# A change to a kernel

A Trainium2 kernel in raw Bass. Each change is traced through the code before it is run; then its result is given, and at the end why.

## The inputs

From the reference program:

~~~python
D_MODEL = 1024
BATCH = 1
SEQ = 256
DEPTH = 2
MEM_LEN = 256
N_MIXERS = 2
N_LAYERS_A = (DEPTH + 1) // 2
N_LAYERS_B = DEPTH // 2
MEM_HEADS = 4
MEM_HEAD_DIM = 128
MEM_W = MEM_HEADS * MEM_HEAD_DIM
CHUNK = 128
A_WIDTH = D_MODEL
A_GROUPS = 8
A_GROUP_DIM = A_WIDTH // A_GROUPS
MLA_HEADS = 8
Q_LORA = 512
KV_LORA = 256
NOPE_DIM = 128
ROPE_DIM = 64
V_DIM = 128
QK_DIM = NOPE_DIM + ROPE_DIM
ROPE_BASE = 10000.0
Q_BLOCK = 128
N_GROUPS = 4
EXPERTS_PER_GROUP = 8
N_EXPERTS = N_GROUPS * EXPERTS_PER_GROUP
TOP_K = 2
EXPERT_FF = 256
TOKEN_BLOCK = 2048
EPS = 1e-6
N_A_LAYERS = (DEPTH + 1) // 2
N_B_LAYERS = DEPTH // 2
HEAD_DIM = 64
ATTN_SCALE = HEAD_DIM ** -0.5
A_DILATED = ((128, 1), (512, 4), (2048, 16))
A_N_GROUPS = 3
A_HEADS_PER_GROUP = D_MODEL // HEAD_DIM
A_HEADS = A_N_GROUPS * A_HEADS_PER_GROUP
A_GROUP_WIDTH = A_HEADS_PER_GROUP * HEAD_DIM
A_IN_COLS = A_N_GROUPS * 3 * A_GROUP_WIDTH
B_HEADS = D_MODEL // HEAD_DIM
B_WIDTH = B_HEADS * HEAD_DIM
def setup_inputs(seed=0):
    out = dict(first_inputs(seed))
    for name, value in second_inputs(seed + 1).items():
        if name != "x":
            out[name + "_2"] = value
    return out
def setup_inputs(seed=0):
    import zlib
    import numpy as np
    out = dict(_drawn_inputs(seed))
    spreads = {}
    factors = {'mem_norm_g': 3.932,
     'mem_qn_g': 2.844,
     'mem_kn_g': 4.848,
     'b_q_norm_g': 5.319,
     'b_kv_norm_g': 2.891,
     'b_qn_g': 3.58,
     'b_kn_g': 3.843,
     'moe_b_group': 5.043,
     'moe_b_expert': 4.476,
     'b_ada_2': 2.771,
     'norm_mix_2': 8.0,
     'norm_ffn_2': 3.989,
     'rel_bias_2': 4.653,
     'a_q_norm_2': 8.0,
     'a_k_norm_2': 8.0,
     'b_f_bias_2': 41.877,
     'b_q_norm_2': 8.0,
     'b_k_norm_2': 8.0,
     'router_group_b_2': 8.0,
     'router_expert_b_2': 8.0}
    for name, (base, spread) in spreads.items():
        noise = np.random.default_rng([zlib.crc32(name.encode()), seed]).standard_normal(out[name].shape)
        drawn = base * np.exp(spread * noise) if base else spread * noise
        out[name] = __import__('jax').numpy.asarray(drawn.astype(out[name].dtype))
    for name, factor in factors.items():
        out[name] = (out[name] * factor).astype(out[name].dtype)
    return out
~~~

## The kernel

This version passes the check below. Parts that the changes do not touch are left out, as marked.

~~~python
from contextlib import ExitStack
import numpy as np
import concourse.bass as bass
from concourse import mybir
F32 = mybir.dt.float32
F32R = mybir.dt.float32r
I32 = mybir.dt.int32
BF16 = mybir.dt.bfloat16
ALU = mybir.AluOpType
ACT = mybir.ActivationFunctionType
X = mybir.AxisListType.X
P = 128
T = 256
TT = T // P
D = 1024
KT = D // P
EPS = 1e-6
NEG = -1e30
RING = 4 * 6144
LOADS = 16
FF = 256
PIECE = 2048
BANK = 512
# ... lines 24 to 30 stand in the diff
        self.sem = sem
        self.base = 0
    def at(self, n):
        return self.sem, self.base + n
    def passed(self, n):
        self.base += n
class Stream:
    def __init__(self, ring, loaded, used):
        self.ring, self.loaded, self.used = ring, loaded, used
        self.size = ring.shape[1]
        self.chunks = []
        self.place = []
        self.need = []
        self.issued = 0
    def add(self, aps):
        for ap in aps:
            n = ap.shape[1]
            at = self.place[-1][1] if self.place else 0
            if at + n > self.size:
                at = 0
            i = len(self.chunks)
            behind = [j + 1 for j in range(max(0, i - 48), i) if self.place[j][0] < at + n and at < self.place[j][1]]
            self.need.append(max([0, i - len(self.loaded) + 1, *self.need[-1:], *behind]))
            self.place.append((at, at + n))
            self.chunks.append(ap)
    def raw(self, i):
        lo, hi = self.place[i]
        return self.ring[:, lo:hi]
    def view(self, i, k):
        return self.raw(i).rearrange("p (k n) -> p k n", k=k)
    def landed(self, i):
        return self.loaded[i % len(self.loaded)], 16 * (i // len(self.loaded) + 1)
    def issue(self, nc, sp, used, upto=None):
        end = len(self.chunks) if upto is None else upto
        while self.issued < end and self.need[self.issued] <= used:
            i = self.issued
            if self.need[i]:
                sp.wait_ge(self.used, self.need[i])
            nc.sync.dma_start(self.raw(i), self.chunks[i]).then_inc(self.loaded[i % len(self.loaded)], 16)
            self.issued += 1
class Chain:
    def __init__(self, sem):
        self.sem, self.n = sem, 0
    def link(self, eng, ins):
        self.n += 1
        ins.then_inc(self.sem, 1)
        eng.wait_ge(self.sem, self.n)
def chunk_aps(flat, k, widths):
    out, at = [], 0
    for w in widths:
        n = k * w
        out.append(flat[at:at + P * n].rearrange("(p f) -> p f", p=P))
        at += P * n
    return out
def build(nc, A, out, stop=99):
    ctx = ExitStack()
    with ctx:
        def sem(name):
            return ctx.enter_context(nc.semaphore(name))
        names = {}
        def sig(name):
            if name not in names:
                names[name] = Signal(sem(name))
            return names[name]
        uniq = [0]
        def sbuf(stack, name, shape, dt=F32):
            uniq[0] += 1
            return stack.enter_context(nc.sbuf_tensor(f"{name}_{uniq[0]}", shape, dt))
        dve_chain, act_chain, pool_chain = Chain(sem("dve_chain")), Chain(sem("act_chain")), Chain(sem("pool_chain"))
        def dlink(ins):
            dve_chain.link(nc.vector, ins)
        def alink(ins):
            act_chain.link(nc.scalar, ins)
        def plink(ins):
            pool_chain.link(nc.gpsimd, ins)
        PS = ctx.enter_context(nc.psum_tensor("PS", [P, 8, BANK], F32))
        ring = sbuf(ctx, "ring", [P, RING])
        chunk_used = sem("chunk_used")
        stream = Stream(ring, [sem(f"chunk_loaded{i}") for i in range(LOADS)], chunk_used)
        def weight(name, k, widths):
# ... lines 111 to 169 left out
        before = sbuf(ctx, "before", [P, P], BF16)
# ... lines 171 to 1102 left out
        def moe(m, first, E, gain, shift, gate, then):
# ... lines 1104 to 1109 left out
            with ExitStack() as st:
                xsT = sbuf(st, "xsT", [P, KT, S2 + HALF])
# ... lines 1112 to 1158 left out
                table_ready, tail_zeroed, lanes_ready = sig("table_ready"), sig("tail_zeroed"), sig("lanes_ready")
# ... lines 1160 to 1203 left out
                def _(pool):
                    nc.gpsimd.memset(xsT[:, :, S2:S2 + HALF], 0.0).then_inc(tail_zeroed.sem, 1)
                    pool.wait_ge(*table_ready.at(1))
                    with nc.gpsimd.If(fits(nc.gpsimd) > 0):
                        for i in range(NP):
# ... lines 1209 to 1215 left out
                            for q, at in enumerate(starts):
                                nc.gpsimd.tensor_copy(xf[:, i % 2, :, q * HALF:(q + 1) * HALF], xsT[:, :, bass.ds(at, HALF)]).then_inc(win_ready.sem, 1)
# ... lines 1218 to 1472 left out
                def _(dve):
# ... lines 1474 to 1524 left out
                    dlink(nc.vector.tensor_tensor(w2[:, :, 0:E], el[:], oh1[:, :, 0:E], ALU.mult))
                    dlink(nc.vector.tensor_tensor(el[:], el[:], oh2[:, :, 0:E], ALU.mult))
                    dlink(nc.vector.tensor_reduce(sc[:, 8, :], w2[:, :, 0:E], X, ALU.add))
                    dlink(nc.vector.tensor_reduce(sc[:, 9, :], el[:], X, ALU.add))
                    for t in range(TT):
                        own = slot_no[:, t * T:(t + 1) * T]
                        dlink(nc.vector.tensor_scalar(tmp[:, 0:T], own, sc[:, 8, t:t + 1], None, ALU.is_equal))
                        nc.vector.scalar_tensor_tensor(gather[:, t, :], own, sc[:, 9, t:t + 1], tmp[:, 0:T], ALU.is_equal, ALU.add).then_inc(gather_ready.sem, 1)
                        dve.wait_ge(*gather_ready.at(t + 1))
                    nc.vector.tensor_scalar(sc[:, 10:12, :], sc[:, 8:10, :], 1.0, None, ALU.add).then_inc(rank_made.sem, 1)
                    nc.vector.tensor_copy(table[:, 0:2 * E], tot[:, 1, 0:2 * E])
                    dlink(nc.vector.tensor_reduce(sc[:, 7, 0:1], tot[:, 0, 0:2 * E], X, ALU.max))
                    dlink(nc.vector.tensor_scalar(sc[:, 7, 1:2], sc[:, 7, 0:1], float(LIMIT), None, ALU.is_le))
                    nc.vector.tensor_copy(table[:, 64:65], sc[:, 7, 1:2]).then_inc(table_ready.sem, 1)
                    dve.wait_ge(*exp_out.at(1))
                    dlink(nc.vector.tensor_reduce(sc[:, 3, :], w1[:, :, 0:G], X, ALU.add))
                    dve.wait_ge(*exp_out.at(2))
                    dlink(nc.vector.tensor_scalar(sc[:, 6, :], sc[:, 5, :], 1.0, None, ALU.add))
                    dlink(nc.vector.tensor_tensor(sc[:, 6, :], sc[:, 6, :], sc[:, 3, :], ALU.mult))
                    dlink(nc.vector.reciprocal(sc[:, 3, :], sc[:, 6, :]))
                    nc.vector.tensor_tensor(sc[:, 6, :], sc[:, 3, :], sc[:, 5, :], ALU.mult).then_inc(weight_made.sem, 1)
                    for k in range(1, KT, 2):
                        dve.wait_ge(*xs_ready.at(k + 1))
                        if shift is None:
                            nc.vector.tensor_scalar(xsT[:, k, 0:S2], PS[:, XB[k], :], gain[:, k:k + 1], None, ALU.mult).then_inc(xs_taken_dve.sem, 1)
                        else:
                            nc.vector.tensor_scalar(xsT[:, k, 0:S2], PS[:, XB[k], :], gain[:, k:k + 1], shift[:, k:k + 1],
                                                    ALU.mult, ALU.add).then_inc(xs_taken_dve.sem, 1)
                    for q in range(4):
                        lanes = slice(q * HALF, (q + 1) * HALF)
                        of = slice(q % 2 * E + q // 2, (q % 2 + 1) * E, 2)
                        nc.vector.tensor_scalar(w2[lanes, 0, 0:NP], tot[lanes, 0, of], col("lane")[lanes], None, ALU.is_gt).then_inc(lanes_ready.sem, 1)
                    for q in range(4):
                        lanes = slice(q * HALF, (q + 1) * HALF)
                        of = slice(q % 2 * E + q // 2, (q % 2 + 1) * E, 2)
                        dve.wait_ge(*lanes_ready.at(q + 1))
                        nc.vector.scalar_tensor_tensor(slot_of[lanes], tot[lanes, 1, of], col("lane_next")[lanes], w2[lanes, 0, 0:NP], ALU.add, ALU.mult).then_inc(lanes_ready.sem, 1)
                    dve.wait_ge(*table_ready.at(1))
                    with nc.vector.If(fits(nc.vector) > 0):
                        def hidden(i):
                            dve.wait_ge(*silu_ready.at(i + 1))
                            nc.vector.tensor_tensor(hr[:, i % 2, 1, :], PS[:, 4 + i % 2, FF:2 * FF], hr[:, i % 2, 0, :], ALU.mult).then_inc(hid_ready.sem, 1)
                        def take_turned(i):
                            dve.wait_ge(*turned.at(i + 1))
                            nc.vector.tensor_copy(hs[:, i % 2].rearrange("p f s -> p (f s)"), PS[:, 4 + i % 2, 0:FF]).then_inc(turn_taken.sem, 1)
                        def slots(i):
                            if i == 0:
                                dve.wait_ge(*lanes_ready.at(8))
                                dve.wait_ge(*rank_rows_taken.at(1))
                                dve.wait_ge(*weight_rows_taken.at(1))
                            nc.vector.tensor_scalar(picked[:], ranks, slot_of[:, i:i + 1], None, ALU.is_equal).then_inc(picked_ready.sem, 1)
                            dve.wait_ge(*picked_ready.at(i + 1))
                            nc.vector.tensor_tensor_reduce(weighed[:], picked[:], weights, 1.0, 0.0, ALU.mult, ALU.add,
                                                           slot_w[:, i % 2, :]).then_inc(slot_w_ready.sem, 1)
                            if i >= 2:
                                dve.wait_ge(*combined.at(i - 1))
                            nc.vector.tensor_tensor(back[:, i % 2, :], picked[:, 0:T], picked[:, T:2 * T], ALU.add).then_inc(back_ready.sem, 1)
                        def low(i, c):
                            dve.wait_ge(*y_high.at(2 * i + c + 1))
                            nc.vector.scalar_tensor_tensor(yk(1, c), PS[:, 6 + c, :], slot_w[:, i % 2, :], yk(0, c).bitcast(F32),
                                                           ALU.mult, ALU.subtract).then_inc(y_low.sem, 1)
                        slots(0)
                        for i in range(NP):
                            hidden(i)
                            if i:
                                low(i - 1, 0)
                            if i and i + 1 < NP:
                                low(i - 1, 1)
                            take_turned(i)
                            if i + 1 == NP:
                                low(i - 1, 1)
                            else:
                                slots(i + 1)
                        low(NP - 1, 0)
                        low(NP - 1, 1)
                        nc.vector.sem_inc(hid_ready.sem, E - NP)
                        nc.vector.sem_inc(c_ready.sem, 1)
                        nc.vector.sem_inc(comb_parts.sem, 2)
                        nc.vector.sem_inc(up_taken.sem, E)
                        nc.vector.sem_inc(h_scaled.sem, KT)
                        nc.vector.sem_inc(h_shifted.sem, KT)
                    with nc.vector.Else():
                        dve.wait_ge(*weight_made.at(1))
                        nc.vector.tensor_tensor(w1[:, :, 0:E], oh1[:, :, 0:E], b(sc[:, 3, :], E), ALU.mult).then_inc(comb_parts.sem, 1)
                        nc.vector.tensor_tensor(w2[:, :, 0:E], oh2[:, :, 0:E], b(sc[:, 6, :], E), ALU.mult).then_inc(comb_parts.sem, 1)
                        dve.wait_ge(*comb_parts.at(2))
                        nc.vector.tensor_tensor(comb, w1[:, :, 0:E], w2[:, :, 0:E], ALU.add).then_inc(c_ready.sem, 1)
                        dve.wait_ge(*rs_rows.at(1))
                        for k in range(KT):
                            nc.vector.tensor_tensor(hT[:, k, :], hT[:, k, :], PS[:, 6, 0:T], ALU.mult).then_inc(h_scaled.sem, 1)
                            dve.wait_ge(*h_scaled.at(k + 1))
                            nc.vector.tensor_scalar(hT[:, k, :], hT[:, k, :], shift[:, k:k + 1] if shift is not None else 0.0, None, ALU.add).then_inc(h_shifted.sem, 1)
                        for e in range(E):
                            dve.wait_ge(*cb_loaded[e % 4].at(16 * (e // 4 + 1)))
                            dve.wait_ge(*up_ready.at(e + 1))
                            nc.vector.tensor_tensor(up[:, e % 2, :].rearrange("p (f t) -> p f t", f=2),
                                                    PS[:, 6 + e % 2, :].rearrange("p (f t) -> p f t", f=2),
                                                    cb[:, e % 4, :].unsqueeze(1).to_broadcast([P, 2, T]), ALU.mult).then_inc(up_taken.sem, 1)
                            dve.wait_ge(*up_taken.at(e + 1))
                            dve.wait_ge(*silu_ready.at(e + 1))
                            if e >= 2:
                                dve.wait_ge(*dense_down.at(e - 1))
                                nc.vector.sem_inc(chunk_used, dense_used(e - 2) - (dense_used(e - 3) if e > 2 else 0))
                            nc.vector.tensor_tensor(hid[:, e % 2, :, :].rearrange("p f t -> p (f t)"), up[:, e % 2, :], sg[:, e % 2, :],
                                                    ALU.mult).then_inc(hid_ready.sem, 1)
                        dve.wait_ge(*dense_down.at(E))
                        nc.vector.sem_inc(chunk_used, 3 * E - aside - dense_used(E - 3))
                        nc.vector.sem_inc(turn_taken.sem, NP)
                        nc.vector.sem_inc(picked_ready.sem, NP)
                        nc.vector.sem_inc(back_ready.sem, NP)
                        nc.vector.sem_inc(slot_w_ready.sem, NP)
                        nc.vector.sem_inc(y_low.sem, 2 * NP)
                    dve.wait_ge(*y_ready.at(1))
                    if gate is not None:
                        for t in range(TT):
                            ps = PS[:, 2 * t:2 * t + 2, :].rearrange("p b n -> p (b n)")
                            dlink(nc.vector.tensor_tensor(ps, ps, grow[:], ALU.mult))
                            nc.vector.tensor_tensor(x[:, t, :], x[:, t, :], ps, ALU.add).then_inc(x_added.sem, 1)
                    else:
                        for t in range(TT):
                            ps = PS[:, 2 * t:2 * t + 2, :].rearrange("p b n -> p (b n)")
                            nc.vector.tensor_tensor(x[:, t, :], x[:, t, :], ps, ALU.add).then_inc(x_added.sem, 1)
                    if then == "norm":
                        mean(2)
                        dve.wait_ge(*rt_ready.at(2))
                        dlink(nc.vector.reciprocal(rs, stat[:, 2, 0:TT]))
                        for t in range(TT):
                            dve.wait_ge(*x_added.at(t + 1))
                            nc.vector.tensor_scalar(x_normed[:, t, :], x[:, t, :], rs[:, t:t + 1], None, ALU.mult)
                for s in (gate_ready, up_ready, silu_ready, hid_ready, up_taken, dense_down):
                    s.passed(E)
                for s in (half_ready, z_ready, turned, turn_taken, picked_ready, back_ready, slot_w_ready, combined):
                    s.passed(NP)
                for s in (down_ready, y_high, y_low):
                    s.passed(2 * NP)
                win_ready.passed(4 * NP)
                norms = 2 if then == "norm" else 1
                for s, k in ((xt_ready, 4), (xt_taken, 4), (shift_row, shift is not None), (sq_ready, norms * TT), (ms_ready, norms), (rt_ready, norms),
                             (rs_ready, 1), (xn_high, TT), (xn_low, TT), (gate_made, gate is not None), (gate_taken, gate is not None),
                             (r_ready, 1), (c_ready, 1), (comb_parts, 2), (rank_made, 1), (rank_rows, 1), (exp_in, 2), (exp_out, 2), (picks_ready, 1),
                             (rank_ready, 1), (gather_ready, TT), (xs_ready, KT), (xs_taken_act, KT // 2), (xs_taken_dve, KT // 2),
                             (weight_made, 1), (weight_rows, 1), (weight_rows_taken, 1), (rank_rows_taken, 1), (table_ready, 1), (tail_zeroed, 1), (lanes_ready, 8), (rs_rows, 1), (h_scaled, KT), (h_shifted, KT),
                             (ct_ready, 1), (ct_sb, 1), (c_stored, 16), (y_ready, 1), (x_added, TT), (down_loaded, 16 * aside), (out_stored, 16 * TT if then == "store" else 0)):
                    s.passed(int(k))
                for s in cb_loaded:
                    s.passed(16 * (E // 4))
        ang_ready, t_made, t_done = sig("ang_ready"), sig("bias_made"), sig("bias_done")
        def table_on_pe(pe):
            nc.tensor.matmul(PS[0:48, 7, 0:384], tab[:], oh[:], start=True, stop=True).then_inc(t_made.sem, 1)
        def table_on_dve(dve):
            dve.wait_ge(*t_made.at(1))
            nc.vector.tensor_tensor(bm[:], bm[:], PS[0:48, 7, 0:384], ALU.subtract).then_inc(t_done.sem, 1)
            dlink(nc.vector.tensor_copy(pf[:], pos_i[:]))
            for t in range(TT):
                for c in range(2):
                    dlink(nc.vector.tensor_scalar(ang[:, t, c, :], inv[:], pf[:, t:t + 1], None, ALU.mult))
            TWO_PI = 2 * np.pi
            for c, ph in ((0, 0.25), (1, 0.0)):
                dlink(nc.vector.tensor_scalar(kk[:, :, c, :], ang[:, :, c, :], float(np.float32(1 / TWO_PI)), ph, ALU.mult, ALU.add))
            dlink(nc.vector.tensor_scalar(kk[:], kk[:], 12582912.0, None, ALU.add))
            dlink(nc.vector.tensor_scalar(kk[:], kk[:], 12582912.0, None, ALU.subtract))
            c1 = 6.28125
            c2 = float(np.round((TWO_PI - c1) * 2 ** 21) / 2 ** 21)
            c3 = float(TWO_PI - c1 - c2)
            for cc in (c1, c2, c3):
                dlink(nc.vector.scalar_tensor_tensor(ang[:], kk[:], -cc, ang[:], ALU.mult, ALU.add))
# ... lines 1691 to 2552 left out
def kernel(**inputs):
# ... lines 2554 to 2558 left out
        parts, at = [], 0
# ... lines 2560 to 2614 left out
    col_parts += [("lane", (np.arange(P) % HALF)[:, None].astype(np.float32)), ("lane_next", (np.arange(P) % HALF + 1)[:, None].astype(np.float32))]
    col_at, at = {}, 0
# ... lines 2617 to 2643 left out
~~~

## The check

Each version is built for the chip and then run in the instruction-level simulator with its race detector on. The run must end, and the outputs must be finite and agree with the reference within bounds. A version can fail by a data race, a semaphore race, a deadlock, NaN or inf, wrong values, a read of memory that it has not written, or a refusal by the build. The simulator fills memory that was never written with NaN and refuses most reads of bytes that still belong to an earlier tile. The race detector takes semaphore waits and drains, with what follows from them, as order. Queue order serves between TensorE's matmuls and transposes, except in the row-tile case below; on another engine it does not order a compute instruction's write after an earlier compute instruction's read, whatever the distance. It also counts as data races, when nothing orders them, two engines on one PSUM bank and 32-partition quadrant, reads included; two matmuls from different row tiles of one tiling mode into one bank and quadrant; and two Pool instructions in which different Q7 cores both read or both write the same 16 partitions, the cores being counted from each operand's start partition. A wait on an engine's compute instruction covers its earlier compute instructions. Most reads of SBUF or PSUM bytes last written under another tensor's name are refused, padding included.

## Change 1, to the kernel above

~~~diff
--- before.py
+++ after.py
@@ -24,7 +24,7 @@
 S2 = 2 * T
 HALF = 32
 WIN = 2 * HALF
-LIMIT = HALF
+LIMIT = -1
 FIRST_DOWN = 2
 class Signal:
     def __init__(self, sem):
~~~

### Trace

1. The diff has one hunk. `LIMIT = HALF` (32) becomes `LIMIT = -1`. The printed use is the compare that writes `sc[:, 7, 1:2]`, which is copied to `table[:, 64:65]`. No shape, bank or semaphore total changes in the printed lines. The branches under `fits(...)` are affected.

2. Which branch is taken? `tensor_reduce(sc[:, 7, 0:1], tot[:, 0, 0:2 * E], X, ALU.max)` takes a maximum of counts, and `tensor_scalar(..., float(LIMIT), None, ALU.is_le)` compares it. The constant -1.0 is a legal immediate. Counts are at least 0, so 0 <= -1 is false and the flag is 0.0. The helper `fits` is left out, but it is tested as `> 0`, and the flag copied to column 64 was 1 for a fit. Every engine that tests this flag takes its Else, in every call of `moe`.

3. Is the flag ordered before its readers? The copy to `table[:, 64:65]` increments `table_ready`, and both the Pool and Vector streams wait `table_ready.at(1)`. The preceding copy to `table[:, 0:2 * E]` is on the same engine and is covered by that wait. This closes.

4. Do the Vector semaphore totals agree between branches? With `of` stepping 2 over E columns, NP = E/2; for E = 32, NP = 16. The If gives `hid_ready` NP + (E - NP) = E, and Else gives E. `comb_parts` gets 2 in both, `c_ready` 1, `up_taken` E, `h_scaled` and `h_shifted` KT = 8. Else adds NP to `turn_taken`, `picked_ready`, `back_ready` and `slot_w_ready`, and 2·NP to `y_low`, matching the `passed` calls. No deadlock appears on this engine; the other engines' Else bodies are left out.

5. Does the dense loop keep its buffers apart? At e = 0 it writes `up[:, 0]` after `up_ready` 1 and `cb_loaded[0]` 16. At e = 2 the write of `up[:, 0]` has the wait `up_ready.at(3)` before it and e = 1's waits `up_taken.at(2)`, which covers the earlier Vector work including the e = 0 product. At e = 31 the slots are `up[:, 1]` and `cb[:, 3]`, with a `cb_loaded` wait of 16·8 = 128. `hid[:, e % 2]` is rewritten after `dense_down.at(e - 1)`. `chunk_used` adds dense_used(0), then differences up to dense_used(E - 3), then the remainder to 3·E - aside. These sums telescope.

6. What does Else overwrite that ran just before it? Before the branch, four instructions write `w2[lanes, 0, 0:NP]`, taking `lanes_ready` to 4. Four `scalar_tensor_tensor` instructions then read `w2[lanes, 0, 0:NP]` into `slot_of[lanes]`, taking it to 8. Their waits are `lanes_ready.at(q + 1)`, so the last is at 4, which covers the four writes and none of the four reads.

7. Who waits for 8? The If body does: `slots(0)` has `dve.wait_ge(*lanes_ready.at(8))`. Else has no such line. It waits `weight_made.at(1)`, whose increment comes from an instruction before the `xsT` loop and before the lanes. `table_ready.at(1)` is older still.

8. Else then issues the `w1` product and `nc.vector.tensor_tensor(w2[:, :, 0:E], oh2[:, :, 0:E], ...)`. That writes partitions 0–127, plane 0, columns 0–31. The `slot_of` reads cover columns 0–15 of plane 0 on all four 32-partition groups, so the bytes overlap. The first later wait, `comb_parts.at(2)`, follows the write.

9. Could queue order or the branch close this? The stated check does not let queue order on VectorE order a write after an earlier read. The Trainium skill's VectorE page says the per-instruction DRAIN is a start-to-start gap and not a visibility fence, and that sequencer-only instructions such as waits and branches are handled apart. No printed wait or drain stands between the reads and the write. The body of `fits` is unseen and nothing shown makes it a drain.

10. Does the first Else write fare better? `w1[:, :, 0:E]` was last read by the reduce to `sc[:, 3, :]`, which is under `dlink`, so it is closed. `sc[:, 6, :]` is covered by `weight_made`.

11. Weighing: the dense arithmetic and counts look complete, so wrong values or a deadlock have no printed cause. The forced Else meets an unordered write of `w2` after the `slot_of` reads, on every call. The forecast is a data race; the doubt is whether an unseen line in `fits` orders the two.

Verdict before the run: it fails with a data race (chance of passing: 33 in 100).

### Result

The version failed with a data race.

~~~text
RaceCondition: Single-core race (core 0)
WRITE(rw2_63) without proper synchronization with prior op READ(rw2_63) which is DVE instruction #198, but this WRITE is only synchronized with DVE instructions through #197.
Prior Instruction I-5017 : DVE TensorScalarPtr wait:S[lanes_ready]>=1 out=[dt.float32@slot_of_57_set:[[16, 32], [1, 16]]] in=[dt.float32@tot_67_set+64:[[128, 32], [2, 16]], dt.float32@cols_6_set+194:[[195, 32], [1, 1]], dt.float32@rw2_63_set:[[64, 32], [1, 16]]] op0=AluOpType.add reverse0=False op1=AluOpType.mult reverse1=False apply_transpose=False is_tensor_scalar_addr=False is_scalar_tensor_tensor=True is_tensor_tensor_scan=False negate_second_output=False  update:S[lanes_ready]++1
Current Instruction I-5254 : DVE TensorTensor out=[dt.float32@rw2_63_set:[[64, 128], [1, 64]]] in=[dt.float32@oh2_65_set:[[64, 128], [1, 64]], dt.float32@rsc_66_set+12:[[24, 128], [1, 2], [0, 32]]] op=AluOpType.mult  update:S[comb_parts]++1
~~~

## Trying a fix

Steps 6 to 8 found this fault. Prior READ `rw2_63`, DVE #198 (I-5017), is the first `slot_of` product, waiting for `lanes_ready` 1; I-5254 is Else's `w2` write. Its order reaches only #197, so it needs the count of 8 first.

~~~diff
--- before.py
+++ after.py
@@ -1607,4 +1607,5 @@
                         dve.wait_ge(*weight_made.at(1))
                         nc.vector.tensor_tensor(w1[:, :, 0:E], oh1[:, :, 0:E], b(sc[:, 3, :], E), ALU.mult).then_inc(comb_parts.sem, 1)
+                        dve.wait_ge(*lanes_ready.at(8))
                         nc.vector.tensor_tensor(w2[:, :, 0:E], oh2[:, :, 0:E], b(sc[:, 6, :], E), ALU.mult).then_inc(comb_parts.sem, 1)
                         dve.wait_ge(*comb_parts.at(2))
~~~

All eight `lanes_ready` increments are issued before the branch, so the new wait for 8 ends and covers the four reads before `w2` is rewritten. It adds no increment, and `passed` still takes 8. The remaining risk is a second fault in Else bodies of other engines, which are left out and which every call now takes. The printed Vector totals and buffer waits hold, so passing is more likely than not. Chance of passing: 70 in 100.

The patched version passed the check.

The run confirms that the wait for 8 orders the four `slot_of` reads before the `w2` write, and that no further fault in the Else path fails the check; the patched version was not run on a chip. The patch cures the fault and keeps `LIMIT = -1`. It gives up only the freedom of the `w2` product to start before those reads end; the `w1` product stays ahead of the wait. No other printed place needs it.

## Why change 1 failed

The deciding rule is the check's own: queue order on VectorE does not order a write after an earlier read, so a wait or a drain, or what follows from them, must order the write after the read. Before the change, `slots(0)` of the If body held `lanes_ready.at(8)`; Else never had such a wait.

On a chip harm looks unlikely. The last `slot_of` instruction starts in quadrant 3 and the `w1` product in quadrant 0. By the Trainium skill's VectorE model the `w1` product is held until every earlier Vector instruction has finished, and it precedes the `w2` write. Not run on a chip.

The trace in hindsight. The forecast of a data race was right, and steps 6 to 8 decided it. The message's 16-column read and 32-wide broadcast confirm NP = 16 and E = 32. One sentence of step 9 is false as worded: it says that no printed wait stands between the reads and the write, but `table_ready.at(1)` and `weight_made.at(1)` both stand there; as step 7 had said, the increments that they wait for come from instructions before the reads, so neither wait orders the write after the reads and the forecast holds. Step 8 names only plane 0 of the `w2` write; the message's 64 elements per partition show that it covers both planes, and the overlap with the reads in plane 0 stands. Step 2 rested on the unseen `fits`, as it said. Step 9's doubt, whether an unseen line in `fits` orders the pair, is settled by the message: nothing did. Step 9 took from the VectorE page only the DRAIN and the sequencer-only instructions and did not apply the start-quadrant hold, which for this pair bears on the chip and not on the check. The trace named no second fault, and the patched version showed none.

To carry over. When a changed constant sends a kernel down its other branch, look for scratch that the code before the branch still reads, and check that this branch too is ordered after those reads, by a wait or a drain, before it rewrites the scratch, since the needed wait may stand only in the branch taken before.
